# A change to a kernel

A Trainium2 kernel in raw Bass for eight cores. Each change is traced through the code before it is run; then its result is given, and at the end why.

## The inputs

From the reference program:

~~~python
D_MODEL = 2048
BATCH = 4
SEQ = 2048
DEPTH = 1
DEC_BATCH = 4
DEC_SEQ = 8192
N_MEM = 256
D_MIX = D_MODEL
EPS = 1e-6
SSD_WIDTH = D_MIX // 2
SSD_HEAD_DIM = 64
SSD_HEADS = SSD_WIDTH // SSD_HEAD_DIM
SSD_GROUPS = 2
SSD_STATE = 128
SSD_CHUNK = 128
D_CONV = 5
CONV_CH = SSD_WIDTH + 2 * SSD_GROUPS * SSD_STATE
DT_MIN = 1e-3
DT_MAX = 1e-1
ATT_WIDTH = D_MIX // 4
ATT_HEAD_DIM = 64
ATT_HEADS = ATT_WIDTH // ATT_HEAD_DIM
ATT_KV_HEADS = 2
WINDOW = 128
BLOCK = 128
MEM_WIDTH = D_MIX - SSD_WIDTH - ATT_WIDTH
MEM_HEADS = 4
MEM_HEAD_DIM = MEM_WIDTH // MEM_HEADS
IN_SIZES = (CONV_CH, SSD_WIDTH, 2 * SSD_HEADS,
            ATT_HEADS * ATT_HEAD_DIM, ATT_KV_HEADS * ATT_HEAD_DIM, ATT_KV_HEADS * ATT_HEAD_DIM, ATT_WIDTH,
            MEM_WIDTH, MEM_WIDTH)
D_IN = sum(IN_SIZES)
def setup_inputs(seed: int = 0) -> dict:
    key = jax.random.key(seed)
    ks = jax.random.split(key, 24)
    f32 = jnp.float32
    def nrm(k, shape, scale):
        return jax.random.normal(k, shape, f32) * scale
    u = jax.random.uniform(ks[8], (DEPTH, 2, SSD_HEADS), f32)
    dt0 = jnp.exp(u * (math.log(DT_MAX) - math.log(DT_MIN)) + math.log(DT_MIN))
    return {
        'x_prompt': nrm(ks[0], (BATCH, SEQ, D_MODEL), 1.0),
        'x_sample': nrm(ks[1], (DEC_BATCH, DEC_SEQ, D_MODEL), 1.0),
        'mem_prompt': nrm(ks[2], (BATCH, N_MEM, D_MODEL), 1.0),
        'mem_sample': nrm(ks[3], (DEC_BATCH, N_MEM, D_MODEL), 1.0),
        'norm_g': 1.0 + nrm(ks[4], (DEPTH, D_MODEL), 0.02),
        'w_in': nrm(ks[5], (DEPTH, D_MODEL, D_IN), D_MODEL ** -0.5),
        'conv_w': nrm(ks[6], (DEPTH, D_CONV, CONV_CH), D_CONV ** -0.5),
        'conv_b': nrm(ks[7], (DEPTH, CONV_CH), 0.02),
        'dt_bias': dt0 + jnp.log(-jnp.expm1(-dt0)),
        'a_log': jnp.log(jax.random.uniform(ks[9], (DEPTH, 2, SSD_HEADS), f32, minval=1.0, maxval=16.0)),
        'd_skip': 1.0 + nrm(ks[10], (DEPTH, SSD_HEADS), 0.02),
        'ssd_norm_g': 1.0 + nrm(ks[11], (DEPTH, SSD_WIDTH), 0.02),
        'q_norm_g': 1.0 + nrm(ks[12], (DEPTH, ATT_HEAD_DIM), 0.02),
        'k_norm_g': 1.0 + nrm(ks[13], (DEPTH, ATT_HEAD_DIM), 0.02),
        'sink': nrm(ks[14], (DEPTH, ATT_HEADS), 0.5),
        'mem_norm_g': 1.0 + nrm(ks[15], (DEPTH, D_MODEL), 0.02),
        'w_mem_kv': nrm(ks[16], (DEPTH, D_MODEL, 2 * MEM_WIDTH), D_MODEL ** -0.5),
        'mq_norm_g': 1.0 + nrm(ks[17], (DEPTH, MEM_HEAD_DIM), 0.02),
        'mk_norm_g': 1.0 + nrm(ks[18], (DEPTH, MEM_HEAD_DIM), 0.02),
        'w_out': nrm(ks[19], (DEPTH, D_MIX, D_MODEL), D_MIX ** -0.5),
    }
~~~

## The kernel

This version passes the check below. Parts that the changes do not touch are left out, as marked.

~~~python
import numpy as np
from contextlib import ExitStack
import concourse.bass as bass
import concourse.mybir as mybir
from concourse.bass_utils import run_bass_kernel_spmd
F32 = mybir.dt.float32
BF16 = mybir.dt.bfloat16
AF = mybir.ActivationFunctionType
ALU = mybir.AluOpType
AX = mybir.AxisListType
D = 2048
KC = 16
NMEM = 256
EPS = 1e-6
XF, XB, XW, XS, BT, BC, SB, REC = 0, 1024, 2048, 3072, 4096, 4352, 4864, 5888
HALF_TOK, HALF_OUT, HALF_MEM, HALVES = 0, 13, 21, 25
GROUP_HALVES = {"kv": (0,), "q": (1, 2), "mq": (3, 4)}
# ... lines 18 to 27 left out
class Sig:
# ... lines 29 to 38 left out
    def at(self, *event):
        if self.counting:
            return self.sem, self.value.get(event, 0)
        return self.sem, self.value[event]
# ... lines 43 to 63 left out
    def tensor_tensor(self, *a, **k):
        return self
    def scalar_tensor_tensor(self, *a, **k):
        return self
# ... lines 68 to 81 left out
    def wait_ge(self, *a, **k):
        return self
    def then_inc(self, *a, **k):
        return self
def build_program(segs):
# ... lines 87 to 94 left out
    xs = [din(f"x{i}", [T, D]) for i, (T, H) in enumerate(segs)]
    mems = [din(f"mem{i}", [NMEM, D]) for i in range(nseg)]
    w_feat = din("w_feat", [12, 128, KC, 128])
    w_big = din("w_big", [HALVES, 128, 4096])
    w_dt = din("w_dt", [128, KC, 32])
    g_norm = din("g_norm", [128, KC])
    g_ssd = din("g_ssd", [128, 8])
    g_mem = din("g_mem", [128, KC])
# ... lines 103 to 114 left out
    ys = [nc.dram_tensor(f"y{i}", [H, D], F32, kind="ExternalOutput").ap() for i, (T, H) in enumerate(segs)]
    wb = nc.dram_tensor("wb", [HALVES, 128, 4096], BF16, kind="Internal").ap()
    hn_st = nc.dram_tensor("hn_st", [n_own + nseg, 128, KC, 128], BF16, kind="Internal").ap()
    ck_st = nc.dram_tensor("ck_st", [n_own, 128, REC], BF16, kind="Internal").ap()
    dt_st = nc.dram_tensor("dt_st", [n_own, 128, 96], F32, kind="Internal").ap()
    with ExitStack() as es:
        def sb(name, shape, dt, stack=es):
            return stack.enter_context(nc.sbuf_tensor(name, list(shape), dt))
# ... lines 123 to 125 left out
        def sig(name, by=1):
            s = Sig(es.enter_context(nc.semaphore(name)), by)
            sigs.append(s)
            return s
        def bank(name):
            s = Bank(es.enter_context(nc.semaphore(name)))
            sigs.append(s)
# ... lines 133 to 145 left out
        with ExitStack() as sweep_a:
            cmat_f = sb("cmat_f", [128, 3, 128], F32, sweep_a)
            wf = sb("wf", [128, 12, KC, 128], BF16, sweep_a)
            hnT = sb("hnT", [128, 8, KC, 128], BF16, sweep_a)
            xin = sb("xin", [128, 2, D], F32, sweep_a)
# ... lines 151 to 158 left out
            hn = sb("hn", [128, D], BF16, sweep_a)
# ... lines 160 to 166 left out
            onesf = sb("onesf", [128, 128], F32, sweep_a)
            wdt_f = bg_in[:, 0, 0:512].rearrange("p (k n) -> p k n", n=32)
            wdt = sb("wdt", [128, KC, 32], BF16, sweep_a)
            gn = sb("gn", [128, KC], F32, sweep_a)
            gs = sb("gs", [128, KC], F32, sweep_a)
            gm = sb("gm", [128, KC], F32, sweep_a)
            convw = sb("convw_s", [128, 12, 5], F32, sweep_a)
# ... lines 174 to 186 stand in the diff
        E = sb("E", [128, 16, 128], BF16)
        PT = sb("PT", [128, 2, 3, 512], BF16)
        PmT = sb("PmT", [128, 2, 512], BF16)
        CBm = sb("CBm", [128, 2, 2, 128], BF16)
        yo = sb("yo", [128, 512], F32)
        yg = sb("yg", [128, 1024], F32)
        oall = sb("oall", [128, D], BF16)
        S = sb("S", [128, 1024], F32)
# ... lines 195 to 199 left out
        sq = sb("sq", [128, 512], F32)
# ... lines 201 to 247 left out
        p_unit = sig("p_unit")
# ... lines 249 to 285 left out
        v_y = sig("v_y")
# ... lines 287 to 319 left out
        conv_no = {k: n for n, k in enumerate(sorted(conv_at, key=lambda k: (conv_at[k], feat_no[k])))}
        convs_of = {}
        for k_ in conv_no:
            convs_of.setdefault(conv_at[k_], []).append(k_)
# ... lines 324 to 326 left out
        for si_, ti_ in AT:
            last_ = max(conv_at[si_, ti_, cb_] for cb_ in feats_of(si_, ti_) if (si_, ti_, cb_) in conv_at)
            j_ = max(last_ + 1, free_from)
            for c_ in (3, 2, 1, 0):
                chunk_no[si_, 4 * ti_ + c_] = len(chunk_no)
                chunk_steps.setdefault(j_, []).append(("tr", si_, 4 * ti_ + c_))
                if 4 * ti_ + c_:
                    chunk_steps.setdefault(j_ + 2, []).append(("st", si_, 4 * ti_ + c_))
# ... lines 335 to 339 left out
        for (si_, ch_), n_ in chunk_no.items():
            if 0 < ch_ <= own[si_]:
                d_sb_before[n_], before_ = before_, n_
# ... lines 343 to 347 left out
        for q_ in range(n_quarters):
            prep_of.setdefault(prep_slots[q_ * len(prep_slots) // n_quarters], []).append(q_)
        def slot_a(j):
            if j < n_feat:
                si, ti, cb = feat_of[j]
                return AT.index((si, ti)), si, ti, cb
# ... lines 354 to 356 left out
        BTL = [(si, ti) for si in range(nseg) for ti in range(own_tiles[si])]
        CH = [(si, ch) for si in range(nseg) for ch in range(own[si])]
        ob_of = {k: n for n, k in enumerate(CH)}
        def keys_of(si, ch):
            NB = segs[si][0] // 128
            return [kb for kb in (ch - 1, ch, ch + 1) if 0 <= kb < NB]
        def kv_no(si, blk):
            return own_base[si] + si + blk
# ... lines 365 to 370 stand in the diff
            if t >= 0 and (t + 1 == len(BTL) or BTL[t + 1][0] != BTL[t][0]):
                kvs.append((BTL[t][0], own[BTL[t][0]]))
            kvs += nxt
            out += [[(("kv", 0),) + k for k in kvs[i:i + 2]] for i in range(0, len(kvs), 2)]
            out += [[(("q", 0),) + k] for k in nxt]
# ... lines 376 to 382 stand in the diff
        waiting = []
        def put_slot(units, steps):
            global_ntr = list(waiting)
            waiting.clear()
            for unit in units:
                plan_b.append(("unit", unit))
            for unit in global_ntr:
                plan_b.append(("ntr", unit))
            plan_b.extend(steps)
            for unit in units:
                if unit[0][0] in ("kv", "q", "mq", "mk"):
                    plan_b.append(("scale", unit))
                    waiting.append(unit)
        MEMB = [(si, mb) for si in range(nseg) for mb in range(2)]
# ... lines 397 to 417 stand in the diff
            put_slot(slot_, [])
        unit_no, group_no, group_key, group_last, group_first, half_no, load_no = {}, {}, [], {}, {}, {}, []
        norm_unit, ntr_no, res_no = {}, {}, {}
        for stage_ in plan_b:
            if stage_[0] == "unit":
                unit_ = stage_[1]
                unit_no[unit_] = len(unit_no)
                if not group_key or group_key[-1] != unit_[0]:
                    group_key.append(unit_[0])
                    group_first[len(group_key) - 1] = unit_
                group_no[unit_] = len(group_key) - 1
                group_last[len(group_key) - 1] = unit_
                if unit_[0][0] == "o":
                    res_no[unit_] = len(res_no)
                if unit_[0][0] in ("kv", "q", "mq", "mk"):
                    norm_unit[unit_] = len(norm_unit)
# ... lines 434 to 438 left out
        for g_, key_ in enumerate(group_key):
# ... lines 440 to 444 left out
        for ob_, (si_, ch_) in enumerate(CH):
            kbs_ = keys_of(si_, ch_)
            uses_ = [("cb",)] + [("s", 0, kb) for kb in kbs_[:2]] + [("s", 0, kb) for kb in kbs_[2:]] + [("s", 1, kb) for kb in kbs_]
            uses_ += [("seg", hq) for hq in range(4)] + [("pv", 0), ("pv", 1), ("ms", 0), ("ms", 1), ("mpv", 0), ("mpv", 1)]
            uses_ += [("y", 0), ("off", 0, 0), ("off", 0, 1), ("y", 1), ("off", 1, 0), ("off", 1, 1), ("st", 0), ("st", 1)]
            for use_ in uses_:
                acc_of[(ob_,) + use_] = turn % 4
# ... lines 452 to 485 left out
        def sp_setup(e):
# ... lines 487 to 498 left out
            for t_, d_, n_ in ((dtb_bc, dtb_d, "dtb"), (A_bc, alog_d, "alog"), (dskip_bc, dskip_d, "dskip"), (gq_bc, gq_d, "gq"),
                               (gk_bc, gk_d, "gk"), (esink, sink_d, "sink"), (gmq_bc, gmq_d, "gmq"), (gmk_bc, gmk_d, "gmk")):
                e.dma_start(out=t_[:], in_=d_.partition_broadcast(128)).then_inc(*d_const(n_))
# ... lines 502 to 518 left out
        def sp_chunk(e, kind, si, ch):
            n = chunk_no[si, ch]
            if kind == "tr" and ch < own[si]:
                ob, c, p = ob_of[si, ch], ch % 4, AT.index((si, ch // 4))
                e.wait_ge(*A[2 + conv_no[si, ch // 4, 11] % 2].at("cv", si, ch // 4, 11))
# ... lines 524 to 530 left out
            if kind == "st" and ch <= own[si]:
                e.wait_ge(*a_Sa.at(n))
                e.dma_start(out=ck_st[ob_of[si, ch - 1], :, SB:REC], in_=Sa_bf[:]).then_inc(*d_sb(n))
        def sp_sweep_a(e):
            sp_setup(e)
            for j in range(n_slots):
# ... lines 537 to 542 left out
                for step in chunk_steps.get(j - 1, []):
                    sp_chunk(e, *step)
                for q in prep_of.get(j, []):
# ... lines 546 to 548 left out
            for step in chunk_steps.get(n_slots - 1, []):
                sp_chunk(e, *step)
        def pe_norm(e, n):
            e.wait_ge(*a_hn.at(n))
            for h in range(2):
                e.wait_ge(*T[h].free_for("hn", n))
                for k in range(8 * h, 8 * h + 8):
                    ins = e.transpose(out=pv[:, k, :], in_=hn[:, k * 128:(k + 1) * 128], identity=identb)
                ins.then_inc(*p_hnT(n, h))
        def pe_feat(e, j):
# ... lines 559 to 566 left out
            s0 = p % 2 * 4
            n = 1 if halo_only(si, ti, cb) else 4
            for k in range(KC):
                ins = e.matmul(psA[j % 2][:, 0:n * 128].rearrange("p (s n) -> p s n", n=128), lhsT=wf[:, cb, k, :], rhs=hnT[:, s0:s0 + n, k, :],
                               start=k == 0, stop=k == KC - 1)
            ins.then_inc(*p_feat(j))
        def pe_conv(e, si, ti, cb):
# ... lines 574 to 579 left out
            for k in range(5):
                ins = e.matmul(psA[2 + n % 2][:], lhsT=Dw[:, cb, k, :], rhs=u[:, j % 15, k:k + 512], start=k == 0, stop=k == 4)
            ins.then_inc(*p_conv(si, ti, cb))
        def pe_dt(e, p):
# ... lines 584 to 587 left out
            for i in range(4):
                for k in range(KC):
                    ins = e.matmul(pd[:, i, :], lhsT=hnT[:, p % 2 * 4 + i, k, :], rhs=wdt[:, k, :], start=k == 0, stop=k == KC - 1)
            ins.then_inc(*p_dt(p))
        def pe_cum(e, p):
# ... lines 593 to 595 left out
            for i in range(4):
                for j, lh in enumerate((Tf_f, Tb_f, onesf[:])):
                    ins = e.matmul(pc[:, i, j, :], lhsT=lh, rhs=dq[:, p % 3, i, 0, :], start=True, stop=True)
            ins.then_inc(*p_cum(p))
        def pe_chunk_a(e, kind, si, ch):
            n, p, c = chunk_no[si, ch], AT.index((si, ch // 4)), ch % 4
            if kind == "tr":
                e.wait_ge(*A[2 + conv_no[si, ch // 4, 9] % 2].at("cv", si, ch // 4, 9))
                for h, cbs, use in ((0, range(8), "x"), (1, range(8, 10), "bt")):
                    e.wait_ge(*T[h].free_for(use, n))
                    for cb in cbs:
                        ins = e.transpose(out=psT[:, cb * 128:(cb + 1) * 128], in_=cv[:, p % 2, cb, c * 128:(c + 1) * 128], identity=identb)
                    ins.then_inc(*p_ctr(n, h))
# ... lines 609 to 615 left out
        def pe_sweep_a(e):
# ... lines 617 to 620 left out
            for j in range(n_slots):
# ... lines 622 to 624 left out
                for key in convs_of.get(j, []):
# ... lines 626 to 632 left out
                for step in chunk_steps.get(j, []):
# ... lines 634 to 662 left out
        def act_conv(e, si, ti, cb):
            n, p = conv_no[si, ti, cb], AT.index((si, ti))
# ... lines 665 to 695 left out
        def act_chunk_a(e, kind, si, ch):
            n = chunk_no[si, ch]
# ... lines 698 to 707 left out
            elif ch <= own[si]:
                e.wait_ge(*Y[1].at("S", n))
                if d_sb_before.get(n) is not None:
                    e.wait_ge(*d_sb.at(d_sb_before[n]))
                e.activation(out=Sa_bf[:], in_=Sa[:], func=AF.Copy).then_inc(*a_Sa(n))
        def act_sweep_a(e):
# ... lines 714 to 720 left out
            for j in range(n_slots):
# ... lines 722 to 727 left out
                for key in convs_of.get(j, []):
# ... lines 729 to 735 left out
                for step in chunk_steps.get(j, []):
# ... lines 737 to 741 left out
        def dve_wf(e, cb):
            e.wait_ge(*d_wf[cb % 2].at(cb))
            e.tensor_tensor(out=wf[:, cb], in0=wf_stage(cb), in1=bc(gn[:], [128, KC, 128], 2), op=ALU.mult).then_inc(*v_wf(cb))
        def dve_Dw(e, cb):
            for k in range(5):
                ins = e.tensor_scalar_mul(out=Dw[:, cb, k, :], in0=cmat_f[:, 0, :], scalar1=convw[:, cb, k:k + 1])
            if cb == 11:
                ins.then_inc(*v_Dw())
        def dve_dt(e, p):
# ... lines 751 to 753 left out
            e.tensor_tensor(out=dtmp[:], in0=psY[:, 512:640].rearrange("p (c n) -> p c n", n=32), in1=bc(dtb_bc[:], [128, 4, 32], 1),
                            op=ALU.add).then_inc(*Y[1]("dt", p))
# ... lines 756 to 766 left out
        def dve_dts(e, p):
            if p < len(AT):
                e.wait_ge(*a_dt.at("dtv", p))
                e.tensor_tensor(out=dq[:, p % 3, :, 0, :], in0=dq[:, p % 3, :, 3, :], in1=bc(A_bc[:], [128, 4, 32], 1), op=ALU.mult).then_inc(*v_dt("a4", p))
            if p:
                e.wait_ge(*a_dt.at("end", p - 1))
                e.tensor_tensor(out=dq[:, (p - 1) % 3, :, 4, :], in0=dq[:, (p - 1) % 3, :, 3, :], in1=dend[:], op=ALU.mult).then_inc(*v_dt("wgt", p - 1))
        def dve_bg(e, q):
# ... lines 775 to 779 left out
            e.tensor_tensor(out=bg_out[:].rearrange("p (k n) -> p k n", n=width), in0=bg_in[:, q % 2, :].rearrange("p (k n) -> p k n", n=width),
                            in1=bc(gcol, [128, k, width], 2), op=ALU.mult).then_inc(*v_bg(q))
        def dve_chunk_a(e, kind, si, ch):
            n, p, c = chunk_no[si, ch], AT.index((si, ch // 4)), ch % 4
            if kind == "tr":
# ... lines 785 to 790 left out
                def scaled(out, by):
                    return e.tensor_tensor(out=heads64(out), in0=heads64(xtok[:]), in1=bc(by, [128, 16, 64], 2), op=ALU.mult)
                if ch:
# ... lines 794 to 796 left out
                if ch < own[si]:
# ... lines 798 to 803 left out
            else:
                opening = ch == segs[si][0] // 128 - 1
# ... lines 806 to 810 left out
                if not opening:
                    e.wait_ge(*a_dt.at("end", p))
                    e.tensor_tensor(out=heads64(Sa[:]), in0=heads64(Sa[:]), in1=bc(dq[:, p % 3, c, 2, 16:32], [128, 16, 64], 2), op=ALU.mult).then_inc(*v_Sa("mul", n))
                    e.wait_ge(*v_Sa.at("mul", n))
                for g in range(2):
                    gs_ = slice(g * 512, (g + 1) * 512)
                    e.wait_ge(*p_sta.at(n, g))
                    if opening:
                        e.tensor_copy(out=Sa[:, gs_], in_=psY[:, gs_]).then_inc(*Y[g]("S", n))
                    else:
                        e.tensor_tensor(out=Sa[:, gs_], in0=Sa[:, gs_], in1=psY[:, gs_], op=ALU.add).then_inc(*Y[g]("S", n))
        def dve_sweep_a(e):
# ... lines 823 to 825 left out
            e.tensor_tensor(out=wdt[:], in0=wdt_f, in1=bc(gn[:], [128, KC, 32], 2), op=ALU.mult).then_inc(*v_par("wdt"))
# ... lines 827 to 832 left out
            e.tensor_tensor(out=gq_bc[:], in0=gq_bc[:], in1=gk_bc[:], op=ALU.mult)
            e.tensor_tensor(out=gmq_bc[:], in0=gmq_bc[:], in1=gmk_bc[:], op=ALU.mult).then_inc(*v_par("gains"))
            e.wait_ge(*v_par.at("gains"))
            for j in range(n_slots):
# ... lines 837 to 851 left out
                for step in chunk_steps.get(j, []):
                    dve_chunk_a(e, *step)
                for q in prep_of.get(j, []):
                    dve_bg(e, q)
        def pool_norm(e, n):
# ... lines 857 to 860 left out
            e.tensor_scalar(out=r, in0=ssx[:, n % 2:n % 2 + 1], scalar1=1.0 / D, scalar2=EPS, op0=ALU.mult, op1=ALU.add).then_inc(*g_rx("mean", n))
# ... lines 862 to 885 left out
                p, si, ti, cb = slot_a(j)
                if j < n_feat and p + 1 < len(AT) and cb in (0, 2, 4, 6):
                    pool_norm(e, 4 * p + 4 + cb // 2)
                if j < n_feat:
                    pool_u(e, j)
        def unit_psum(u):
            b = unit_no[u] % 2
            return Y[b], psY[:, b * 512:(b + 1) * 512]
# ... lines 894 to 900 stand in the diff
            return rec[:, m % 2, 0:4096].bitcast(F32)
        def ntr_psum(u):
            b = ntr_no[u] % 2
            return T[b], psT[:, b * 1024:b * 1024 + 512]
        def score_split(ob):
            si, ch = CH[ob]
            uses = [(g, kb) for g in range(2) for kb in keys_of(si, ch)]
            return (uses[:2], uses[2:5], uses[5:]) if len(uses) == 6 else (uses[:2], uses[2:], [])
        def opening(ob):
            return CH[ob][1] == 0
        def closing(ob):
            return CH[ob][1] == own[CH[ob][0]] - 1
        def acc(ob, *use):
            return A[acc_of[(ob,) + use]], psA[acc_of[(ob,) + use]]
        def last_reader(n):
            for si in range(nseg):
                if n <= kv_no(si, own[si]):
                    return ob_of[si, min(n - kv_no(si, 0) + 1, own[si] - 1)]
        def kv_unit(si, blk):
            return ("kv", 0), si, blk
        def head_shape(u):
            return {"kv": (2, 64), "q": (8, 64), "mq": (4, 128), "mk": (4, 128)}[u[0][0]]
        def sp_group(e, g):
            if g < len(group_key):
                for i, h in enumerate(half_no[g]):
                    if h >= 4:
                        e.wait_ge(*p_unit.at(group_last[half_group[h - 4]]))
                    e.dma_start(out=wring[:, h % 4, :], in_=wb[halves_of(group_key[g])[i]]).then_inc(*d_w[h % 4](h))
        def sp_hn_back(e, ob):
            si, blk = CH[ob]
            e.dma_start(out=hnB[:, ob % 4], in_=hn_st[kv_no(si, blk)]).then_inc(*d_hn[ob % 4](ob))
        def sp_hn_beyond(e, si):
            e.dma_start(out=hnL[:], in_=hn_st[kv_no(si, own[si])]).then_inc(*d_hn[4](si))
        def sp_rec(e, ob):
            if ob < len(CH):
# ... lines 936 to 947 left out
        def sp_sweep_b(e):
# ... lines 949 to 957 left out
            e.dma_start(out=zs[:].rearrange("p a n -> p (a n)")[:, 0:6144].bitcast(F32).rearrange("p (a n) -> p a n", n=512), in_=alibi_d).then_inc(*d_alibi())
            for m, (si, mb) in enumerate(MEMB):
# ... lines 960 to 965 left out
                sp_rec(e, ob)
            for stage in plan_b:
                if stage[0] == "unit":
                    u = stage[1]
                    g = group_no[u]
                    if u == group_first[g] and g:
                        sp_group(e, g + 1)
                    for n, key in res_of.items():
                        if unit_no[key] == unit_no[u] + 2:
                            sp_res(e, n)
                    if u[0] == ("z", 3) and unit_ob(u) + 4 < len(CH):
                        e.wait_ge(*p_unit.at(u))
                        sp_hn_back(e, unit_ob(u) + 4)
                    if u[0][0] == "kv" and u[2] == own[u[1]] and u[1] + 1 < nseg:
                        e.wait_ge(*p_unit.at(u))
                        sp_hn_beyond(e, u[1] + 1)
                if stage[0] == "s1" and stage[1]:
                    sp_rec(e, stage[1] + 1)
            for s in d_y:
                e.wait_ge(*s.all())
        def pe_unit(e, u):
# ... lines 987 to 991 left out
            if kind in ("mk", "mv"):
                src = oT[:, MEMB.index((si, blk))]
                for h in range(2):
                    e.wait_ge(*T[h].at("hn", "m", MEMB.index((si, blk))))
            elif kind == "o":
                src = oT_of(unit_ob(u))
                for h in range(2):
                    e.wait_ge(*T[h].at("o", unit_ob(u)))
# ... lines 1000 to 1002 left out
            else:
                src = hnB[:, unit_ob(u) % 4]
                e.wait_ge(*d_hn[unit_ob(u) % 4].at(unit_ob(u)))
            Yb, psum = unit_psum(u)
            e.wait_ge(*Yb.free_for("unit", u))
            halves = half_no[g]
            for k in range(KC):
                if kind == "kv":
                    ins = e.matmul(psum[:, 0:256], lhsT=src[:, k, :], rhs=wring[:, halves[0] % 4, k * 256:(k + 1) * 256], start=k == 0, stop=k == KC - 1)
                else:
                    ins = e.matmul(psum, lhsT=src[:, k, :], rhs=wring[:, halves[k // 8] % 4, k % 8 * 512:(k % 8 + 1) * 512], start=k == 0, stop=k == KC - 1)
            ins.then_inc(*p_unit(u))
        def pe_ntr(e, u):
            n = norm_unit[u]
            e.wait_ge(*(v_qn.at(n) if u[0][0] in ("kv", "mk") else unit_psum(u)[0].at("unit", u)))
            Tb, psum = ntr_psum(u)
            e.wait_ge(*Tb.free_for("ntr", u))
            for i in range(1 if u[0][0] == "kv" else 4):
                ins = e.transpose(out=psum[:, i * 128:(i + 1) * 128], in_=qn[:, n % 2, i * 128:(i + 1) * 128], identity=identb)
            ins.then_inc(*p_ntr(u))
        def pe_memory(e, m):
            e.wait_ge(*a_hn.at("m", m))
            for h in range(2):
                e.wait_ge(*T[h].free_for("hn", "m", m))
                for k in range(8 * h, 8 * h + 8):
                    ins = e.transpose(out=pv[:, k, :], in_=oall[:, k * 128:(k + 1) * 128], identity=identb)
                ins.then_inc(*p_hnT("m", m, h))
        def pe_scores(e, ob, uses):
            si, ch = CH[ob]
            for g, kb in uses:
                Ab, psum = acc(ob, "s", g, kb)
                e.wait_ge(*ntr_psum(kv_unit(si, kb))[0].at("ntr", kv_unit(si, kb)))
                e.wait_ge(*Ab.free_for("PT", ob, g, kb))
                ks = slice(g * 64, (g + 1) * 64)
                e.matmul(psum[:], lhsT=kT[ks, kv_no(si, kb) % 12, :], rhs=qT[ks, ob % 8, :], start=True, stop=False)
                e.matmul(psum[:], lhsT=identb, rhs=alibi_b[:, (kb - ch + 1) * 2 + g, :], start=False, stop=True).then_inc(*p_s(ob, g, kb))
# ... lines 1039 to 1045 left out
        def pe_pv(e, ob, g):
            si, ch = CH[ob]
            kbs = keys_of(si, ch)
# ... lines 1049 to 1051 left out
            po = psum[:, 0:260].rearrange("p (h n) -> p h n", n=65)
            for r in range(4):
                for n, kb in enumerate(kbs):
                    ins = e.matmul(po[:, r, :], lhsT=PT[:, g, kb - ch + 1, r * 128:(r + 1) * 128], rhs=vaug[:, kv_no(si, kb) % 12, g, :],
                                   start=n == 0, stop=n == len(kbs) - 1)
            ins.then_inc(*p_pv(ob, g))
        def pe_ms(e, ob, mc):
            si, ch = CH[ob]
            Ab, psum = acc(ob, "ms", mc)
            e.wait_ge(*ntr_psum((("mq", 0), si, ch))[0].at("ntr", (("mq", 0), si, ch)))
            e.wait_ge(*Ab.free_for("Pm", ob, mc))
            for h in range(4):
                ins = e.matmul(psum[:, h * 128:(h + 1) * 128], lhsT=mkT[:, si, h, mc * 128:(mc + 1) * 128], rhs=mqT[:, ob % 6, h * 128:(h + 1) * 128],
                               start=True, stop=True)
            ins.then_inc(*p_ms(ob, mc))
        def pe_mpv(e, ob, hp):
            si, ch = CH[ob]
# ... lines 1069 to 1071 left out
            po = psum[:, 0:258].rearrange("p (h n) -> p h n", n=129)
            for hh in range(2):
                for mc in range(2):
                    h = 2 * hp + hh
                    ins = e.matmul(po[:, hh, :], lhsT=PmT[:, mc, h * 128:(h + 1) * 128], rhs=mvaug[:, si, mc, h, :], start=mc == 0, stop=mc == 1)
            ins.then_inc(*p_mpv(ob, hp))
        def pe_y(e, ob, g):
# ... lines 1079 to 1083 left out
            for h in range(8 * g, 8 * g + 8):
                out = psum[:, (h - 8 * g) * 64:(h - 8 * g + 1) * 64]
                e.matmul(out, lhsT=E[:, h, :], rhs=r[:, XF + h * 64:XF + (h + 1) * 64], start=False, stop=False)
                ins = e.matmul(out, lhsT=X[:, 1, h, :], rhs=r[:, XB + h * 64:XB + (h + 1) * 64], start=False, stop=h == 8 * g + 7)
            ins.then_inc(*p_y(ob, g))
# ... lines 1089 to 1103 left out
        def pe_otr(e, ob):
            e.wait_ge(*a_o.at(ob))
            e.wait_ge(*acc(ob, "mpv", 1)[0].at("mo", ob, 1))
            for h in range(2):
                e.wait_ge(*T[h].free_for("o", ob))
                for k in range(8 * h, 8 * h + 8):
                    ins = e.transpose(out=pv[:, k, :], in_=oall[:, k * 128:(k + 1) * 128], identity=identb)
                ins.then_inc(*p_otr(ob, h))
        def pe_step(e, step, ob):
            r = rec[:, ob % 2]
            if step == "s0":
# ... lines 1115 to 1117 left out
                for g in range(2):
                    ins = e.matmul(psum[:, g * 128:(g + 1) * 128], lhsT=r[:, BC + g * 128:BC + (g + 1) * 128],
                                   rhs=r[:, BC + (2 + g) * 128:BC + (3 + g) * 128], start=True, stop=True)
                ins.then_inc(*p_cb(ob))
                q = ("q", 0), CH[ob][0], CH[ob][1]
# ... lines 1123 to 1130 left out
            elif step == "s3":
# ... lines 1132 to 1134 left out
            elif step == "s4":
# ... lines 1136 to 1138 left out
            elif step == "s5":
# ... lines 1140 to 1144 left out
            elif step == "s7":
                pe_off(e, ob, 0, 1)
                pe_y(e, ob, 1)
            elif step == "s8":
# ... lines 1149 to 1152 left out
            elif step == "otr":
                pe_otr(e, ob)
        def pe_sweep_b(e):
# ... lines 1156 to 1159 left out
            for stage in plan_b:
                if stage[0] == "unit":
# ... lines 1162 to 1164 left out
                elif stage[0] == "x0":
                    for si, mb in MEMB:
                        e.wait_ge(*ntr_psum((("mk", 0), si, mb))[0].at("ntr", (("mk", 0), si, mb)))
                        e.wait_ge(*unit_psum((("mv", 0), si, mb))[0].at("unit", (("mv", 0), si, mb)))
                elif stage[0] in STEPS:
                    pe_step(e, *stage)
        def act_memory(e, m):
# ... lines 1172 to 1176 left out
            e.activation(out=oall[:], in_=xm(m), func=AF.Square, accum_out=ssx[:, m % 2:m % 2 + 1]).then_inc(*a_sq("m", m))
            e.wait_ge(*g_rx.at("m", m))
            e.activation(out=oall[:], in_=xm(m), func=AF.Identity, scale=rstdx[:, m % 2:m % 2 + 1]).then_inc(*a_hn("m", m))
            e.wait_ge(*p_hnT.at("m", m, 1))
            e.activation(out=oT[:, m, 8:16, :], in_=pv[:, 8:16, :], func=AF.Copy).then_inc(*T[1]("hn", "m", m))
        def sq_free(e, u):
            n = sq_users.index(u)
            if n:
                before = sq_users[n - 1]
                e.wait_ge(*(v_ss.at(norm_unit[before]) if before in norm_unit else unit_psum(before)[0].at("unit", before)))
        def act_unit(e, u):
            (kind, i), si, blk = u
            Yb, psum = unit_psum(u)
            if kind == "o":
                return
            e.wait_ge(*p_unit.at(u))
            if kind == "mv":
                e.activation(out=mvaug[:, si, blk, :, 0:128], in_=psum.rearrange("p (h d) -> p h d", d=128), func=AF.Copy).then_inc(*Yb("unit", u))
            elif kind == "z":
                sq_free(e, u)
                e.activation(out=sq[:], in_=psum, func=AF.Tanh, scale=0.5).then_inc(*a_th(u))
            else:
                n = norm_unit[u]
                sq_free(e, u)
                if kind == "kv":
# ... lines 1202 to 1204 left out
                    e.activation(out=sq[:, 0:128], in_=psum[:, 0:128], func=AF.Square).then_inc(*a_usq(n))
                else:
                    e.activation(out=sq[:], in_=psum, func=AF.Square).then_inc(*a_usq(n))
        def act_scores(e, ob, uses):
            si, ch = CH[ob]
            for g, kb in uses:
                Ab, psum = acc(ob, "s", g, kb)
                e.wait_ge(*p_s.at(ob, g, kb))
                if ob:
                    e.wait_ge(*p_pv.at(ob - 1, g))
                e.activation(out=PT[:, g, kb - ch + 1, :], in_=psum[:], func=AF.Exp, scale=0.125).then_inc(*Ab("PT", ob, g, kb))
# ... lines 1216 to 1221 left out
        def act_y2(e, ob, g):
            e.wait_ge(*v_y.at("g", ob, g))
# ... lines 1224 to 1226 left out
            e.activation(out=oall[:, g * 512:(g + 1) * 512], in_=yg[:, g * 512:(g + 1) * 512], func=AF.Square, accum_out=ss2[:, g:g + 1]).then_inc(*a_y2(ob, g))
        def act_on(e, ob):
# ... lines 1229 to 1231 left out
            for g in range(2):
                gs_ = slice(g * 512, (g + 1) * 512)
                ins = e.activation(out=oall[:, gs_], in_=yg[:, gs_], func=AF.Identity, scale=rs2[:, g:g + 1])
            ins.then_inc(*a_o(ob))
        def act_step(e, step, ob):
            if step == "s0":
# ... lines 1238 to 1244 left out
            elif step == "s3":
                act_seg(e, ob, 2)
                act_seg(e, ob, 3)
            elif step == "s4":
# ... lines 1249 to 1254 left out
            elif step == "s8":
                act_y2(e, ob, 0)
            elif step == "s9":
                act_y2(e, ob, 1)
                if not closing(ob):
                    e.wait_ge(*acc(ob, "st", 1)[0].at("S", ob, 1))
                    e.wait_ge(*p_off.at(ob, 1, 0))
                    e.activation(out=Sbf[:], in_=S[:], func=AF.Copy).then_inc(*a_Sbf(ob))
            elif step == "otr":
                for h in range(2):
# ... lines 1265 to 1272 stand in the diff
            for m in range(len(MEMB)):
                act_memory(e, m)
            for stage in plan_b:
                if stage[0] == "unit":
                    act_unit(e, stage[1])
                elif stage[0] == "on":
                    act_on(e, stage[1])
                elif stage[0] in STEPS:
                    if stage[0] == "s0" and stage[1]:
                        act_on(e, stage[1] - 1)
                    act_step(e, *stage)
        def dve_unit(e, u):
            (kind, i), si, blk = u
            Yb, psum = unit_psum(u)
# ... lines 1287 to 1295 stand in the diff
                e.wait_ge(*d_res[n % 4].at(n))
                e.tensor_tensor(out=res[:, n % 4, :], in0=psum, in1=res[:, n % 4, :], op=ALU.add).then_inc(*Yb("unit", u))
            elif kind != "mv":
                n = norm_unit[u]
                nh, hd = head_shape(u)
                e.wait_ge(*a_usq.at(n))
                if n >= 2:
                    e.wait_ge(*g_rs.at("mean", n - 2))
                e.tensor_reduce(out=ssn[:, n % 2, 0:nh], in_=sq[:, 0:nh * hd].rearrange("p (h d) -> p h d", d=hd), axis=AX.X, op=ALU.add).then_inc(*v_ss(n))
        def dve_scale(e, u):
# ... lines 1306 to 1308 left out
            Yb, psum = unit_psum(u)
# ... lines 1310 to 1315 left out
            if kind in ("q", "mq"):
                e.tensor_tensor(out=out, in0=p3, in1=by, op=ALU.mult).then_inc(*Yb("unit", u))
                return
            mid, gain = (kt, gq_bc) if kind == "kv" else (yo, gmq_bc)
# ... lines 1320 to 1322 left out
            e.tensor_tensor(out=m3, in0=p3, in1=by, op=ALU.mult).then_inc(*Yb("unit", u))
            e.wait_ge(*Yb.at("unit", u))
            e.tensor_tensor(out=out, in0=m3, in1=bc(gain[:], [128, nh, hd], 1), op=ALU.mult).then_inc(*v_qn(n))
        def dve_ntr(e, u):
# ... lines 1327 to 1331 left out
            elif kind == "kv":
# ... lines 1333 to 1336 left out
            else:
                ob = unit_ob(u)
# ... lines 1339 to 1342 left out
        def dve_X(e, ob, d, half):
            if ob >= len(CH):
# ... lines 1345 to 1349 left out
            e.tensor_tensor(out=X[:, d, h0:h0 + 8, :], in0=bc(recf(ob)[:, d * 16 + h0:d * 16 + h0 + 8], [128, 8, 128], 2),
                            in1=bc((Tf_b, Tb_b)[d], [128, 8, 128], 1), op=ALU.mult).then_inc(*v_X(ob, d, half))
        def dve_M(e, ob, hq):
# ... lines 1353 to 1355 left out
            e.tensor_tensor(out=X[:, 1, hs, :], in0=E[:, hs, :], in1=bc(CBm[:, 1, hq // 2, :], [128, 4, 128], 1), op=ALU.mult).then_inc(*v_M("b", ob, hq))
            e.wait_ge(*v_M.at("b", ob, hq))
            e.tensor_tensor(out=E[:, hs, :], in0=E[:, hs, :], in1=bc(CBm[:, 0, hq // 2, :], [128, 4, 128], 1), op=ALU.mult).then_inc(*v_M(ob, hq))
        def dve_pv(e, ob, g):
            Ab, psum = acc(ob, "pv", g)
            po = psum[:, 0:260].rearrange("p (h n) -> p h n", n=65)
            dn = den[:, g]
            e.wait_ge(*p_pv.at(ob, g))
            e.tensor_tensor(out=dn, in0=po[:, :, 64], in1=esink[:, 4 * g:4 * g + 4], op=ALU.add).then_inc(*v_den("sum", ob, g))
            e.wait_ge(*v_den.at("sum", ob, g))
            e.reciprocal(out=dn, in_=dn).then_inc(*v_den("rec", ob, g))
            e.wait_ge(*v_den.at("rec", ob, g))
            if ob:
# ... lines 1369 to 1375 stand in the diff
            Ab, psum = acc(ob, "mpv", hp)
            po = psum[:, 0:258].rearrange("p (h n) -> p h n", n=129)
            dn = den[:, 2 + hp]
            e.wait_ge(*p_mpv.at(ob, hp))
            e.reciprocal(out=dn[:, 0:2], in_=po[:, :, 128]).then_inc(*v_den("m", ob, hp))
# ... lines 1381 to 1387 stand in the diff
            Ab, psum = acc(ob, "off", g, d)
            e.wait_ge(*p_off.at(ob, g, d))
            if d == 0 and (g or ob):
                e.wait_ge(*(v_y.at("g", ob, 0) if g else v_y.at("g", ob - 1, 1)))
            by = recf(ob)[:, 32 + 16 * d + 8 * g:32 + 16 * d + 8 * g + 8]
            out = psum if d else yo
            done = v_y("off", ob, g) if d else Ab("off", ob, g, d)
            e.tensor_tensor(out=heads64(out[:]), in0=heads64(psum[:]), in1=bc(by, [128, 8, 64], 2), op=ALU.mult).then_inc(*done)
        def dve_y(e, ob, g):
# ... lines 1397 to 1399 left out
            e.tensor_tensor(out=yo[:], in0=yo[:], in1=psum[:], op=ALU.add).then_inc(*Ab("y", ob, g))
        def dve_gate(e, ob, g):
            gs_ = slice(g * 512, (g + 1) * 512)
            e.wait_ge(*acc(ob, "y", g)[0].at("y", ob, g))
            Ab, psum = acc(ob, "off", g, 1)
            e.wait_ge(*v_y.at("off", ob, g))
            e.tensor_tensor(out=yo[:], in0=yo[:], in1=psum[:], op=ALU.add).then_inc(*Ab("off", ob, g, 1))
# ... lines 1407 to 1413 stand in the diff
                cbp = psum[:, 0:256].rearrange("p (g n) -> p g n", n=128)
                if opening(ob):
                    if ob:
                        e.wait_ge(*p_off.at(ob - 1, 1, 0))
                    e.memset(Sbf[:], 0.0).then_inc(*v_S("zero", ob))
                e.wait_ge(*p_cb.at(ob))
                if ob:
                    e.wait_ge(*v_M.at(ob - 1, 3))
                e.tensor_tensor(out=CBm[:, 0, :, :], in0=cbp, in1=bc(Tf_b, [128, 2, 128], 1), op=ALU.mult)
                e.tensor_tensor(out=CBm[:, 1, :, :], in0=cbp, in1=bc(Tb_b, [128, 2, 128], 1), op=ALU.mult).then_inc(*Ab("CB", ob))
# ... lines 1424 to 1426 left out
            elif step == "s3":
# ... lines 1428 to 1430 left out
            elif step == "s4":
                dve_pv(e, ob, 1)
                dve_X(e, ob + 1, 0, 0)
            elif step == "s5":
# ... lines 1435 to 1437 left out
            elif step == "s6":
                dve_off(e, ob, 0, 0)
                dve_y(e, ob, 0)
                if not opening(ob):
                    e.wait_ge(*a_Sbf.at(ob - 1))
                    e.tensor_tensor(out=heads64(S[:]), in0=heads64(S[:]), in1=bc(recf(ob)[:, 64:80], [128, 16, 64], 2), op=ALU.mult).then_inc(*v_S("mul", ob))
            elif step == "s7":
# ... lines 1445 to 1447 left out
            elif step == "s8":
# ... lines 1449 to 1452 left out
            elif step == "s9":
# ... lines 1454 to 1457 left out
                for g in range(2):
                    Ab, psum = acc(ob, "st", g)
                    gs_ = slice(g * 512, (g + 1) * 512)
                    e.wait_ge(*p_st.at(ob, g))
                    if opening(ob):
                        e.tensor_copy(out=S[:, gs_], in_=psum[:]).then_inc(*Ab("S", ob, g))
                    else:
                        e.tensor_tensor(out=S[:, gs_], in0=S[:, gs_], in1=psum[:], op=ALU.add).then_inc(*Ab("S", ob, g))
                dve_X(e, ob + 1, 1, 1)
        def dve_sweep_b(e):
            wait_sweep_a(e)
            e.wait_ge(*d_alibi.at())
            e.tensor_copy(out=alibi_b[:], in_=zs[:].rearrange("p a n -> p (a n)")[:, 0:6144].bitcast(F32).rearrange("p (a n) -> p a n", n=512)).then_inc(*v_par("alibi"))
            for m in range(len(MEMB)):
                e.wait_ge(*p_hnT.at("m", m, 0))
                e.tensor_copy(out=oT[:, m, 0:8, :], in_=pv[:, 0:8, :]).then_inc(*T[0]("hn", "m", m))
            e.wait_ge(*v_par.at("alibi"))
            for stage in plan_b:
                if stage[0] == "unit":
# ... lines 1477 to 1481 left out
                elif stage[0] == "x0":
# ... lines 1483 to 1485 left out
                elif stage[0] in STEPS:
                    dve_step(e, *stage)
        def pool_memory(e, m):
# ... lines 1489 to 1492 left out
            e.tensor_scalar(out=r, in0=ssx[:, m % 2:m % 2 + 1], scalar1=1.0 / D, scalar2=EPS, op0=ALU.mult, op1=ALU.add).then_inc(*g_rx("m mean", m))
            e.wait_ge(*g_rx.at("m mean", m))
            e.tensor_tensor(out=r, in0=r, in1=mhalf[:, 0:1], op=ALU.pow).then_inc(*g_rx("m", m))
        def pool_unit(e, u):
            (kind, i), si, blk = u
            if kind == "o":
                n = res_no[u]
                e.wait_ge(*unit_psum(u)[0].at("unit", u))
                e.dma_start(out=ys[si][blk * 128:(blk + 1) * 128, i * 512:(i + 1) * 512], in_=res[:, n % 4, :]).then_inc(*d_y[n % 4](n))
            elif u in norm_unit:
# ... lines 1503 to 1506 left out
                if n >= 2:
                    before = norm_unit_of[n - 2]
                    e.wait_ge(*unit_psum(before)[0].at("unit", before))
                e.tensor_scalar(out=r, in0=ssn[:, n % 2, 0:nh], scalar1=1.0 / hd, scalar2=EPS, op0=ALU.mult, op1=ALU.add).then_inc(*g_rs("mean", n))
                e.wait_ge(*g_rs.at("mean", n))
                e.tensor_tensor(out=r, in0=r, in1=mhalf[:, 0:nh], op=ALU.pow).then_inc(*g_rs(n))
        def pool_sweep_b(e):
# ... lines 1514 to 1518 left out
            for stage in plan_b:
                if stage[0] == "unit":
                    pool_unit(e, stage[1])
                elif stage[0] == "s9":
# ... lines 1523 to 1526 left out
                    e.tensor_scalar(out=rs2[:], in0=ss2[:], scalar1=1.0 / 512, scalar2=4 * EPS, op0=ALU.mult, op1=ALU.add).then_inc(*g_y("mean", ob))
# ... lines 1528 to 1556 left out
def _consts():
# ... lines 1558 to 1565 left out
    s_ = i[:, None]
    t_ = i[None, :]
    for o in range(3):
        dist = np.abs(t_ - s_ - 128 * (o - 1)).astype(np.float32)
# ... lines 1570 to 1576 left out
def _rows(W):
    return W.reshape(KC, 128, W.shape[1]).transpose(1, 0, 2)
# ... lines 1579 to 1581 left out
def _core_params(p, rev):
    w_in = p["w_in"]
    xbc, zssd, dtc, q, k, v, zatt, mq, zmem = np.split(w_in, np.cumsum([1536, 1024, 32, 512, 128, 128, 512, 512])[:], axis=1)
# ... lines 1585 to 1593 left out
    q = q.reshape(D, 2, 4, 64).transpose(0, 2, 1, 3).reshape(D, 512)
    kv = np.ascontiguousarray(_rows(np.concatenate([k, v], axis=1))).reshape(128, 4096)
    big = [kv] + _halves(np.concatenate([q, mq, zssd, zatt, zmem], axis=1)) + _halves(p["w_out"]) + _halves(p["w_mem_kv"])
    cmat, al = _consts()
    f = np.float32
    out = {
        "w_feat": np.ascontiguousarray(_rows(xbc).reshape(128, KC, 12, 128).transpose(2, 0, 1, 3)),
        "w_big": np.stack(big),
        "w_dt": np.ascontiguousarray(np.concatenate([dt_f, dt_b], 1).reshape(KC, 128, 32).transpose(1, 0, 2)),
        "g_norm": np.ascontiguousarray(p["norm_g"].reshape(KC, 128).T),
        "g_ssd": np.ascontiguousarray(p["ssd_norm_g"].reshape(8, 128).T),
        "g_mem": np.ascontiguousarray(p["mem_norm_g"].reshape(KC, 128).T),
# ... lines 1606 to 1621 left out
def run_layer(seq_groups, params, n_pairs):
# ... lines 1623 to 1627 left out
    for c in range(2 * n_pairs):
        kk, par = c // 2, c % 2
        m = dict(cp[par])
        for i, (x, mem) in enumerate(seq_groups):
# ... lines 1632 to 1634 left out
        in_maps.append(m)
    res = run_bass_kernel_spmd(nc, in_maps, core_ids=list(range(2 * n_pairs)))
    outs = []
    for i, (x, mem) in enumerate(seq_groups):
        T = x.shape[1]
        H = T // 2
        y = np.empty((n_pairs, T, D), np.float32)
# ... lines 1642 to 1654 left out
~~~

## The check

Each version is built for the chip and then run in the instruction-level simulator with its race detector on. The run must end, and the outputs must be finite and agree with the reference within bounds. A version can fail by a data race, a semaphore race, a deadlock, NaN or inf, wrong values, a read of memory that it has not written, or a refusal by the build. The simulator fills memory that was never written with NaN and refuses most reads of bytes that still belong to an earlier tile.

## Change 1, to the kernel above

~~~diff
--- before.py
+++ after.py
@@ -174,13 +174,13 @@
             convb = sb("convb_s", [128, 12], F32, sweep_a)
         wring = sb("wring", [128, 4, 4096], BF16)
         hnB = sb("hnB", [128, 4, KC, 128], BF16)
-        zs = sb("zs", [128, 6, D], BF16)
+        zs = sb("zs", [128, 5, D], BF16)
         hnL = sb("hnL", [128, KC, 128], BF16)
         qT = sb("qT", [128, 8, 512], BF16)
         mqT = sb("mqT", [128, 6, 512], BF16)
         kT = sb("kT", [128, 12, 128], BF16)
         vaug = sb("vaug", [128, 12, 2, 65], BF16)
-        oT = sb("oT", [128, 5, KC, 128], BF16)
+        oT = sb("oT", [128, 6, KC, 128], BF16)
         rec = sb("rec", [128, 2, REC], BF16)
         dts = sb("dts", [128, 2, 96], F32)
         X = sb("X", [128, 2, 16, 128], BF16)
@@ -365,6 +365,7 @@
         def blocks_b(t):
             si, ti = BTL[t]
             return [(si, 4 * ti + i) for i in range(4)]
+        Z_ORDER = (2, 3, 0, 1)
         def dense_of(t):
             kvs, out = [], []
             nxt = blocks_b(t + 1) if t + 1 < len(BTL) else []
@@ -376,7 +377,7 @@
             if t >= 1:
                 out += [[(("o", i),) + k] for i in range(4) for k in blocks_b(t - 1)]
             out += [[(("mq", 0),) + k] for k in nxt]
-            out += [[(("z", i),) + k] for i in range(4) for k in nxt]
+            out += [[(("z", i),) + k] for i in Z_ORDER for k in nxt]
             return out
         STEPS = ("s0", "s1", "otr", "s2", "s3", "s4", "s5", "s6", "s7", "s8", "s9")
         plan_b = []
@@ -397,21 +398,20 @@
         for kind_ in ("mk", "mv"):
             for si_, mb_ in MEMB:
                 put_slot([((kind_, 0), si_, mb_)], [])
-        for slot_ in dense_of(-1):
-            put_slot(slot_, [])
-        put_slot([], [])
-        plan_b.append(("x0",))
-        for t_ in range(len(BTL)):
-            slots_ = dense_of(t_)
-            keys_ = blocks_b(t_)
-            for c_ in range(4):
-                ob_ = ob_of[keys_[c_]]
-                mine_ = slots_[len(slots_) * c_ // 4:len(slots_) * (c_ + 1) // 4]
-                steps_ = [(s_, ob_ - 1 if s_ == "otr" else ob_) for s_ in STEPS if s_ != "otr" or ob_]
-                if not mine_:
-                    put_slot([], steps_)
-                for i_, units_ in enumerate(mine_):
-                    put_slot(units_, steps_[len(steps_) * i_ // len(mine_):len(steps_) * (i_ + 1) // len(mine_)])
+        dense_ = [slot_ for t_ in range(-1, len(BTL)) for slot_ in dense_of(t_)]
+        opens_ = dense_.index([(("z", Z_ORDER[1]),) + CH[0]]) - 3
+        needs_ = dense_.index([(("z", Z_ORDER[0]),) + CH[-4]]) - 2
+        pace_ = (needs_ - opens_, len(CH) - 4)
+        steps_at = {}
+        for ob_ in range(len(CH)):
+            steps_ = [(s_, ob_ - 1 if s_ == "otr" else ob_) for s_ in STEPS if s_ != "otr" or ob_]
+            for i_, step_ in enumerate(steps_):
+                at_ = opens_ + (ob_ * len(steps_) + i_) * pace_[0] // (pace_[1] * len(steps_))
+                steps_at.setdefault(min(at_, len(dense_) - 1), []).append(step_)
+        for n_, slot_ in enumerate(dense_):
+            if n_ == opens_:
+                plan_b.append(("x0",))
+            put_slot(slot_, steps_at.get(n_, []))
         put_slot([], [])
         plan_b += [("on", len(CH) - 1), ("otr", len(CH) - 1)]
         for slot_ in [[(("o", i),) + k] for i in range(4) for k in blocks_b(len(BTL) - 1)]:
@@ -894,7 +894,7 @@
         def unit_ob(u):
             return ob_of[u[1], u[2]]
         def oT_of(ob):
-            return hnB[:, ob % 4] if ob >= len(CH) - 4 else oT[:, ob % 5]
+            return hnB[:, ob % 4] if ob >= len(CH) - 4 else oT[:, ob % 6]
         def recf(ob):
             return dts[:, ob % 2, :]
         def xm(m):
@@ -1265,8 +1265,8 @@
                     e.wait_ge(*p_otr.at(ob, h))
                     if ob >= len(CH) - 4:
                         e.wait_ge(*p_unit.at((("z", 3),) + CH[ob]))
-                    elif ob >= 5:
-                        e.wait_ge(*p_unit.at((("o", 3),) + CH[ob - 5]))
+                    elif ob >= 6:
+                        e.wait_ge(*p_unit.at((("o", 3),) + CH[ob - 6]))
                     e.activation(out=oT_of(ob)[:, 8 * h:8 * h + 8, :], in_=pv[:, 8 * h:8 * h + 8, :], func=AF.Copy).then_inc(*T[h]("o", ob))
         def act_sweep_b(e):
             wait_sweep_a(e)
@@ -1287,9 +1287,9 @@
             if kind == "z":
                 ob = unit_ob(u)
                 e.wait_ge(*a_th.at(u))
-                if ob >= 6:
-                    e.wait_ge(*v_y.at("g", ob - 6, 1))
-                e.scalar_tensor_tensor(out=zs[:, ob % 6, i * 512:(i + 1) * 512], in0=sq[:], scalar=1.0, in1=psum, op0=ALU.add, op1=ALU.mult).then_inc(*Yb("unit", u))
+                if ob >= 5:
+                    e.wait_ge(*v_y.at("g", ob - 5, 1))
+                e.scalar_tensor_tensor(out=zs[:, ob % 5, i * 512:(i + 1) * 512], in0=sq[:], scalar=1.0, in1=psum, op0=ALU.add, op1=ALU.mult).then_inc(*Yb("unit", u))
             elif kind == "o":
                 n = res_no[u]
                 e.wait_ge(*p_unit.at(u))
@@ -1369,7 +1369,7 @@
                 e.wait_ge(*p_otr.at(ob - 1, 1))
             for r in range(4):
                 c0 = 1024 + (4 * g + r) * 64
-                ins = e.scalar_tensor_tensor(out=oall[:, c0:c0 + 64], in0=po[:, r, 0:64], scalar=dn[:, r:r + 1], in1=zs[:, ob % 6, c0:c0 + 64],
+                ins = e.scalar_tensor_tensor(out=oall[:, c0:c0 + 64], in0=po[:, r, 0:64], scalar=dn[:, r:r + 1], in1=zs[:, ob % 5, c0:c0 + 64],
                                              op0=ALU.mult, op1=ALU.mult)
             ins.then_inc(*Ab("o", ob, g))
         def dve_mpv(e, ob, hp):
@@ -1381,7 +1381,7 @@
             e.wait_ge(*v_den.at("m", ob, hp))
             for hh in range(2):
                 c0 = 1536 + (2 * hp + hh) * 128
-                ins = e.scalar_tensor_tensor(out=oall[:, c0:c0 + 128], in0=po[:, hh, 0:128], scalar=dn[:, hh:hh + 1], in1=zs[:, ob % 6, c0:c0 + 128],
+                ins = e.scalar_tensor_tensor(out=oall[:, c0:c0 + 128], in0=po[:, hh, 0:128], scalar=dn[:, hh:hh + 1], in1=zs[:, ob % 5, c0:c0 + 128],
                                              op0=ALU.mult, op1=ALU.mult)
             ins.then_inc(*Ab("mo", ob, hp))
         def dve_off(e, ob, g, d):
@@ -1407,7 +1407,7 @@
             e.wait_ge(*Ab.at("off", ob, g, 1))
             if ob:
                 e.wait_ge(*a_o.at(ob - 1))
-            e.tensor_tensor(out=yg[:, gs_], in0=yo[:], in1=zs[:, ob % 6, gs_], op=ALU.mult).then_inc(*v_y("g", ob, g))
+            e.tensor_tensor(out=yg[:, gs_], in0=yo[:], in1=zs[:, ob % 5, gs_], op=ALU.mult).then_inc(*v_y("g", ob, g))
         def dve_step(e, step, ob):
             if step == "s0":
                 Ab, psum = acc(ob, "cb")
~~~

### Trace

1. The hunks, in order.
 - `zs` goes from 6 to 5 rows of 4096 bytes, `oT` from 5 to 6 rows of 4096 bytes.
 - `Z_ORDER = (2, 3, 0, 1)` reorders the z units in `dense_of`.
 - The plan loop is replaced: one flat `dense_` list, with steps spread by `opens_`, `needs_` and `pace_`; `x0` moves to slot `opens_`.
 - `oT_of` and the ACT `otr` wait use modulus and lag 6.
 - `dve_unit` for z uses modulus 5 and waits for `v_y.at("g", ob - 5, 1)`.
 - `dve_pv`, `dve_mpv` and `dve_gate` read `zs[:, ob % 5]`.

2. Space and other users of the two buffers. The change is -4096 + 4096 bytes per partition, so the total is unchanged. The alibi staging takes `[:, 0:6144]` of a flat `zs`, now 5 * 2048 = 10240 elements, so it fits. `oT[:, m]` is used with m below `len(MEMB)` = 2 * nseg = 4, inside 6 rows. This closes.

3. Dense slot numbers. With sequences of 2048 and 8192 and `H = T // 2`, own blocks are 8 and 32, so `CH` has 40 entries and `BTL` has 10 tiles. `dense_of(-1)` gives 2 kv slots (0-1), 4 q (2-5), 4 mq (6-9), and 16 z: z2 at 10-13, z3 at 14-17, z0 at 18-21, z1 at 22-25. `dense_of(0)` has no o units because of `if t >= 1`: kv 26-27, q 28-31, mq 32-35, z2 36-39, z3 40-43, z0 44-47, z1 48-51. t = 1 to 6 have 42 each, starting at 52, 94, 136, 178, 220, 262. t = 7 has three kv slots and 43 in all (304-346). t = 8 has 42, starting at 347. t = 9 starts at 389 and holds 17, so the list ends at 406.

4. The pace. `opens_` is 14 - 3 = 11. z2 of `CH[-4]` = ob 36 stands at 347 + 2 + 4 + 16 + 4 = 373, so `needs_` is 371 and `pace_` is (360, 36), which is 10 slots per chunk. For ob 0, which has 10 steps, step i is at 11 + i. For later ob, with 11 steps, it is at 11 + (11 * ob + i) * 10 // 11. The last steps of ob 39 would reach slot 410 and are clamped to 405, so none is dropped.

5. Does each z unit precede its reader for ob 0? s7 is at 18, s8 at 19, s9 at 20. z1 for ob 0 is a unit of slot 22. `dve_gate(0, 1)` reads `zs[:, 0, 512:1024]` and its waits name only the y and off events, none of them a z unit. ACT's s9 runs `act_y2(e, ob, 1)`, which starts with `e.wait_ge(*v_y.at("g", ob, g))`. The exact step of the gate is in left-out lines, but ACT reaches z1's Tanh at slot 22 only after s9 at slot 20. A gate before slot 22 therefore reads row 0 before z1 is written, leaving alibi staging bytes there. A gate placed after it would leave DVE waiting for `a_th` behind a blocked ACT. So ob 0 is already faulty, by stale values at least.

6. Does the row reuse with 5 rows close? z writes wait for the gate of ob - 5, and both are DVE work in one instruction stream, so the gate must come earlier in `plan_b`. ob 5: z2 at slot 37, gate of ob 0 about slot 20; this holds. ob 6: z2 at slot 38, and ob 1's s9 is at 11 + 21 * 10 // 11 = 30; this holds.

7. ob 7: z2 is the unit of slot 39 and writes row 7 % 5 = 2, waiting for `v_y.at("g", 2, 1)`. For ob 2 the step indices are s7 = 8, s8 = 9, s9 = 10: s7 is at 11 + 300 // 11 = 38, s8 at 11 + 310 // 11 = 39, s9 at 11 + 320 // 11 = 40. `put_slot` appends the units before `plan_b.extend(steps)`, so in slot 39 the z unit stands ahead of s8.

8. Could the gate of ob 2, half 1, sit in s7 at slot 38? The DVE step bodies of s7 to s9 are partly left out. The printed PE s7 issues `pe_off(e, ob, 0, 1)` and `pe_y(e, ob, 1)` only; the off products for g = 1, which the gate needs through `v_y.at("off", ob, g)`, are not in it. `act_y2(ob, 0)` belongs to s8 and `act_y2(ob, 1)` to s9, matching a gate for g = 1 in s8 or s9. On that reading DVE stops at the z unit of ob 7 for an increment that a later instruction of its own queue makes. No other engine increments `v_y` for that event. This is a self-wait, whatever the timing.

9. The z units behind it, at slots 40 and later, sit in the same stalled stream. ACT then stops at `act_y2(2, 0)` or `act_y2(2, 1)`, and PE behind the unevacuated banks.

10. The oT lag, checked independently. `otr` for ob runs at 22 + 10 * ob. ob 6: slot 82, o3 of ob 0 at 70; this holds. ob 10: slot 122, o3 of ob 4 at 94 + 6 + 12 = 112; this holds. ob 30: slot 322, while o3 of ob 24 is at 304 + 7 + 12 = 323. ACT would wait there for a PE unit planned after s2 and the later unit work; PE passes only if no step between them needs ACT. For ob 34 the gap is wider: otr at 362, o3 of ob 28 at 365, with s2 to s4 of ob 35 between them. PE's score and PV work there depends on ACT's exponentials, so a second cycle is likely.

11. Weighing. The gate of ob 0 reads row 0 before z1 is written, which by itself would give bad values. The run does not reach an end, however: DVE's wait at ob 7's z2 stands ahead of the gate that satisfies it, on every schedule, and step 10 suggests further waits of this kind. The forecast is a hang. The remaining doubt is the left-out position of the second gate and whether stale values are reported first.

Verdict before the run: it deadlocks (chance of passing: 3 in 100).

### Result

The version failed with a data race.

~~~text
RaceCondition: Single-core race (core 0)
READ(hnB) without proper synchronization with prior op WRITE(hnB) that updates d_hn0 to 32, but this READ only waited on d_hn0 >= 16. The prior op is SDMA packets on HWDGE queue of SP (qSPDynamicHW) engines 0,1,2,3,4,5,6,7,8,9,10,11,12,13,14,15 (#539 on engine 0).
Prior Instruction I-1205 :  SP DMACopy out=[dt.bfloat16@hnB_set:[[8192, 128], [1, 2048]]] in=[dt.bfloat16@hn_st_set+1048576:[[2048, 128], [1, 2048]]] queue=qSPDynamicHW mode=Copy oob_is_err=True cce_op=AluOpType.bypass single_packet=False ant_dge_precooked=True  update:S[d_hn0]+=16
Current Instruction I-13344 :  PE Matmult out=[dt.float32@psY_set:[[1024, 128], [1, 512]]] in=[dt.bfloat16@wring_set+4096:[[16384, 128], [1, 512]], dt.bfloat16@hnB_set:[[8192, 128], [1, 128]]] start_tensor_calc=True stop_tensor_calc=False tile_size=(128, 128) tile_position=(0, 0) 
~~~

## Trying a fix

The message: PE reads `hnB` row 0 after waiting for `d_hn0 >= 16`, while the SP load that brings it to 32 is unordered. Offset 1048576 is four `hn_st` records, so the load is block 4's. `sp_hn_back` follows `("z", 3)`, formerly last; `Z_ORDER = (2, 3, 0, 1)` leaves z0 and z1 still reading the row. The load must follow `Z_ORDER[-1]`; so must the `otr` wait before reusing `hnB`. The plan has faults too. z1 of block 0 is slot 22 after s9 at 20; z1 of block 36 is slot 385 after s9 at 380. Opening at 14 and pacing to 377 cures both and step 10's lag. Step 8's self-wait needs z2 and z3 to wait only for their own readers.

~~~diff
--- before.py
+++ after.py
@@ -400,6 +400,6 @@
                 put_slot([((kind_, 0), si_, mb_)], [])
         dense_ = [slot_ for t_ in range(-1, len(BTL)) for slot_ in dense_of(t_)]
-        opens_ = dense_.index([(("z", Z_ORDER[1]),) + CH[0]]) - 3
-        needs_ = dense_.index([(("z", Z_ORDER[0]),) + CH[-4]]) - 2
+        opens_ = dense_.index([(("z", Z_ORDER[1]),) + CH[0]])
+        needs_ = dense_.index([(("z", Z_ORDER[1]),) + CH[-4]])
         pace_ = (needs_ - opens_, len(CH) - 4)
         steps_at = {}
@@ -974,5 +974,5 @@
                         if unit_no[key] == unit_no[u] + 2:
                             sp_res(e, n)
-                    if u[0] == ("z", 3) and unit_ob(u) + 4 < len(CH):
+                    if u[0] == ("z", Z_ORDER[-1]) and unit_ob(u) + 4 < len(CH):
                         e.wait_ge(*p_unit.at(u))
                         sp_hn_back(e, unit_ob(u) + 4)
@@ -1265,5 +1265,5 @@
                     e.wait_ge(*p_otr.at(ob, h))
                     if ob >= len(CH) - 4:
-                        e.wait_ge(*p_unit.at((("z", 3),) + CH[ob]))
+                        e.wait_ge(*p_unit.at((("z", Z_ORDER[-1]),) + CH[ob]))
                     elif ob >= 6:
                         e.wait_ge(*p_unit.at((("o", 3),) + CH[ob - 6]))
@@ -1289,5 +1289,10 @@
                 e.wait_ge(*a_th.at(u))
                 if ob >= 5:
-                    e.wait_ge(*v_y.at("g", ob - 5, 1))
+                    if i == 2:
+                        e.wait_ge(*acc(ob - 5, "pv", 1)[0].at("o", ob - 5, 1))
+                    elif i == 3:
+                        e.wait_ge(*acc(ob - 5, "mpv", 1)[0].at("mo", ob - 5, 1))
+                    else:
+                        e.wait_ge(*v_y.at("g", ob - 5, 1))
                 e.scalar_tensor_tensor(out=zs[:, ob % 5, i * 512:(i + 1) * 512], in0=sq[:], scalar=1.0, in1=psum, op0=ALU.add, op1=ALU.mult).then_inc(*Yb("unit", u))
             elif kind == "o":
~~~

Every `hnB` reload and reuse now follows z1. s8 of blocks 0 and 36 meets z1 at slots 22 and 385; units stand before steps. z2 of block 7 at 39 follows `dve_pv` of block 2 at 38, and z3 at 43 follows the likely s5 at 39. `otr` 30 and 34 stand at 328 and 368, after 323 and 365. Space is unchanged. The tight slots rest on left-out positions of `dve_mpv` and `dve_gate`, and left-out waits may hold another cycle. Chance of passing: 77 in 100.

The patched version passed the check.

The run confirms the patched version as a whole; it was not run on a chip. Naming `Z_ORDER[-1]` cures the race and undoes nothing of the change. The pacing and the split z waits are not proven separately, and they rest in part on left-out positions of `dve_gate` and `dve_mpv`. The steps open at slot 14, three slots later than in the change as made. The printed lines show no further place to mend.

## Why change 1 failed

The rule that decides the case: SP may refill a slot of `hnB` only once the last reader of the old block is done. It follows from `src = hnB[:, unit_ob(u) % 4]` in `pe_unit`, which every z unit of a block uses. Before the change `for i in range(4)` put z3 last, so a wait that named z3 covered all four.

A chip could be harmed: the Trainium skill's page "DMA: Bandwidth & Descriptors" says that any semaphore wait of a DMA happens on the issuing sequencer before dispatch. SP's wait names only z3, so nothing makes this DMA wait for z0 and z1, and z0 can multiply ob 4's rows. This was not run on a chip.

The trace in hindsight. No step visited the users of z3. Step 1 noted that `Z_ORDER` "reorders the z units" and step 3 placed z3 at 14-17 and z0 at 18-21, but neither asked which wait took z3 as the last z. The printed `if u[0] == ("z", 3) and unit_ob(u) + 4 < len(CH)` beside `sp_hn_back` shows a refill released at slot 14 against a read at slot 18.

Step 11 is false in ranking the self-wait at slot 39 first: slot 18 comes earlier.

Step 9 likely names the wrong stop for ACT. If gate 0 stands in left-out lines of s7, `act_y2(2, 0)` is satisfied from slot 38. ACT would then stop at slot 40 in `sq_free` for z3 of ob 4, which waits for DVE's z2 of ob 7 and stands ahead of `act_y2(2, 1)`.

Step 10 misplaces steps, because units stand ahead of the steps of their slot. s2 of ob 31 is at slot 323, behind o3 of ob 24, so for ob 30 no step lies between `otr` and the unit it waits for. For ob 34 only s2 (363) and s3 (364) of ob 35 lie between; s4 is at 365, behind the unit.

Step 5 asked about z1 for ob 0 only. The same recount fails late in the list: s9 of ob 32 is at 340 with z1 at 343.

The slot numbers printed in steps 4 to 7 recount correctly. The faults of steps 5 and 8 look real, and that of ob 34 in step 10 stays possible, but no run showed any of them. The patched version lacks them by its arithmetic: s9 of ob 0 is at 23, z2 of ob 7 waits only for the `pv` readers of ob 2 at 38, and both late `otr` steps follow their o3 units.

To carry over. When a change reorders units that share a source buffer, search every wait that names one unit as the last reader, such as `("z", 3)`, and check that it is still last before the refill.
